# A change to a kernel

A Trainium2 kernel in Tile. Each change is traced through the code before it is run; then its result is given, and at the end why.

## The inputs

From the reference program:

~~~python
D_MODEL = 1024
BATCH = 1
SEQ = 256
DEPTH = 1
A_HEADS = 8
A_HEAD_DIM = 64
A_WIDTH = A_HEADS * A_HEAD_DIM
MOBA_BLOCK = 256
MOBA_TOPK = 3
MOBA_QCHUNK = 32
ROPE_THETA = 10000.0
B_HEADS = 4
B_HEAD_DIM = 128
B_WIDTH = B_HEADS * B_HEAD_DIM
MLSTM_CHUNK = 64
CONV_WIDTH = 4
D_FF = ((8 * D_MODEL + 3 * 256 - 1) // (3 * 256)) * 256
NORM_EPS = 1e-6
IN_SIZES = [A_WIDTH, A_WIDTH, A_WIDTH,
            2 * B_WIDTH,
            B_WIDTH, B_WIDTH,
            B_HEADS, B_HEADS,
            D_MODEL, D_MODEL]
IN_WIDTH = sum(IN_SIZES)
IN_SPLITS = [int(s) for s in np.cumsum(IN_SIZES)[:-1]]
DEPTH_2 = 2
CHUNK = 64
HEAD_DIM = 64
N_SELF_HEADS = 12
N_DIFF_HEADS = 6
N_MEM_HEADS = 4
N_MEM = 256
SELF_WIDTH = N_SELF_HEADS * HEAD_DIM
MEM_WIDTH = N_MEM_HEADS * HEAD_DIM
IN_WIDTH_2 = 3 * SELF_WIDTH + MEM_WIDTH
LEFT_CHUNKS = 8
BAND = (LEFT_CHUNKS + 1) * CHUNK
REL_CLIP = 128
N_REL = 2 * REL_CLIP + 1
Q_BLOCK = 128
D_FF_2 = 2816
EPS = 1e-6
NEG_INF = -1e30
N_MIXERS = 2
def setup_inputs(seed=0):
    out = dict(first_inputs(seed))
    for name, value in second_inputs(seed + 1).items():
        if name != "x":
            out[name + "_2"] = value
    return out
def setup_inputs(seed=0):
    import zlib
    import numpy as np
    out = dict(_drawn_inputs(seed))
    spreads = {}
    factors = {'norm_mix_g': 3.149,
     'b_igate': 64.0,
     'mlstm_norm_g': 6.111,
     'norm_ffn_g': 3.304,
     'ffn1_norm_2': 4.41,
     'mix_norm_2': 3.773,
     'mem_norm_2': 8.0,
     'mem_q_norm_2': 8.0,
     'mem_k_norm_2': 8.0,
     'a_q_norm_2': 8.0,
     'a_k_norm_2': 8.0,
     'a_rel_bias_2': 4.225,
     'b_q_norm_2': 8.0,
     'b_k_norm_2': 7.133,
     'b_lambda_k1_2': 5.093,
     'b_lambda_k2_2': 5.672,
     'b_subln_2': 51.632,
     'ffn2_norm_2': 5.145}
    for name, (base, spread) in spreads.items():
        noise = np.random.default_rng([zlib.crc32(name.encode()), seed]).standard_normal(out[name].shape)
        drawn = base * np.exp(spread * noise) if base else spread * noise
        out[name] = __import__('jax').numpy.asarray(drawn.astype(out[name].dtype))
    for name, factor in factors.items():
        out[name] = (out[name] * factor).astype(out[name].dtype)
    return out
~~~

## The kernel

This version passes the check below. Parts that the changes do not touch are left out, as marked.

~~~python
import math
from collections import deque
from contextlib import ExitStack
import concourse.bass as bass
import concourse.tile as tile
from concourse import mybir
from concourse._compat import with_exitstack
F32 = mybir.dt.float32
FR = mybir.dt.float32r
BF16 = mybir.dt.bfloat16
I32 = mybir.dt.int32
AF = mybir.ActivationFunctionType
ALU = mybir.AluOpType
AX = mybir.AxisListType
PSUM = bass.MemoryType.PSUM
EPS = 1e-6
LAMBDA_INIT = 0.8 - 0.6 * math.exp(-0.3)
NJ = 11
RAW_BUFS = 3
W_BUFS = 8
C_BUFS = 11
C2_BUFS = 10
SPLIT_AHEAD = 4
LOAD_AHEAD = 2
CRIT = 300
SPLIT_W = 512
C_ID, C_AI = 0, 128
C_INV = 256
C_N = 288
D_TRI, D_ONE, D_COS, D_SIN, D_CAUS, D_MLM, D_CHK = 0, 128, 256, 384, 512, 640, 768
D_N = 896
G_MIX1, G_FFN1B, G_F1, G_MX, G_MEM, G_F2 = 0, 8, 16, 32, 48, 64
G_CONV = 80
G_AQ, G_AK, G_MQ, G_MK, G_SUB = 112, 113, 114, 116, 118
G_FIN = 119
G_N = 127
R_GATE, R_MLG, R_BQ, R_BK, R_LAM, R_FIN = 0, 8, 520, 584, 648, 904
R_N = 1928
class Ready:
    def __init__(self):
        self.at = None
class Order:
    def __init__(self):
        self.now = 0.0
        self.tasks = []
    def ready(self, event, after):
        event.at = self.now + after
    def _due(self, wait):
        if isinstance(wait, float):
            return wait
        at = [e.at for e in wait]
        return math.inf if None in at else max(at, default=0.0)
    def spawn(self, task):
        self.tasks.append([task, self.now])
    def run(self):
        again = True
        while again:
            again = False
            for entry in list(self.tasks):
                if self._due(entry[1]) <= self.now:
                    again = True
                    wait = next(entry[0], None)
                    if wait is None:
                        self.tasks.remove(entry)
                    else:
                        entry[1] = wait if isinstance(wait, list) else self.now + wait
    def tick(self, cost):
        self.now += cost
        self.run()
    def until(self, *events):
        self.run()
        while self._due(events) > self.now:
            nxt = min([self._due(w) for _, w in self.tasks] + [self._due(events)])
            assert nxt < math.inf
            self.now = max(self.now, nxt)
            self.run()
    def finish(self):
        while self.tasks:
            self.now = max(self.now, min(self._due(w) for _, w in self.tasks))
            self.run()
# ... lines 81 to 96 left out
):
    nc = tc.nc
    pe, act, dve, pool = nc.tensor, nc.scalar, nc.vector, nc.gpsimd
    ctx.enter_context(tc.manual_schedule(engines={mybir.EngineType.PE}))
    side = Order()
    base = ctx.enter_context(tc.tile_pool(name="base", bufs=1))
    sm = ctx.enter_context(tc.tile_pool(name="sm", bufs=4))
    wp = ctx.enter_context(tc.tile_pool(name="wp", bufs=1))
    tmp = ctx.enter_context(tc.tile_pool(name="tmp", bufs=2))
    psg = ctx.enter_context(tc.tile_pool(name="psg", bufs=6, space=PSUM))
    pst = ctx.enter_context(tc.tile_pool(name="pst", bufs=2, space=PSUM))
    def bank():
        return psg.tile([128, 512], F32, tag="g", name="bank")
    def trbank():
        return pst.tile([128, 512], F32, tag="t", name="trbank")
    def mm(out, lhsT, rhs, start, stop):
        pe.matmul(out=out, lhsT=lhsT, rhs=rhs, start=start, stop=stop)
        n = rhs.free_size()
        side.now += n / 2400 if rhs.dtype != F32 else max(n, 128) / 600
    def flip(out, in_, identity=None):
        pe.transpose(out=out, in_=in_, identity=ident if identity is None else identity)
        side.now += 0.11
    def crit():
        return tc.high_priority(offset=CRIT)
    def small(n, name):
        return sm.tile([128, n], F32, tag=f"s{n}", name=name)
    h = [base.tile([128, 1024], F32, name=f"h{t}") for t in range(2)]
    cst = base.tile([128, C_N], F32, name="cst")
    gc = base.tile([128, G_N], F32, name="gc")
    for c in range(2):
        nc.sync.dma_start(out=h[0][:, 512 * c:512 * c + 512], in_=x[0:128, 512 * c:512 * c + 512])
    nc.scalar.dma_start(out=cst, in_=consts)
    nc.scalar.dma_start(out=gc, in_=cols)
    ident = cst[:, C_ID:C_ID + 128]
    anti = cst[:, C_AI:C_AI + 128]
    mhalf = base.tile([128, 16], F32, name="mhalf")
    pool.memset(mhalf, -0.5)
    act.activation(out=small(1, "warm"), in_=mhalf[:, 0:1], func=AF.Square)
    def row_bcast(tile_, lo, n):
        nc.sync.dma_start(out=tile_, in_=rows[0:1, lo:lo + n].to_broadcast([128, n]))
    stream = {"load": 0, "split": 0}
    raws, parts = {}, {}
    NP = weights.shape[0]
    def load_to(n):
        while stream["load"] < min(n, NP):
            i = stream["load"]
            r = wp.tile([128, 2048], F32, tag="raw", bufs=RAW_BUFS, name="raw")
            n_dma = 2 if i == 0 else 1
            for q in range(n_dma):
                w = 2048 // n_dma
                nc.sync.dma_start(out=r[:, w * q:w * q + w], in_=weights[i, :, w * q:w * q + w])
            if i == 1:
                nc.sync.dma_start(out=h[1], in_=x[128:256, :])
            raws[i] = r
            stream["load"] += 1
    def split(hi, lo, src):
        act.copy(out=hi, in_=src)
        dve.tensor_tensor(out=lo, in0=src, in1=hi.bitcast(F32), op=ALU.subtract)
    def split_to(n):
        while stream["split"] < min(n, 2 * NP):
            i, m = divmod(stream["split"], 2)
            load_to(i + 1 + LOAD_AHEAD)
            r = raws[i]
            hi = wp.tile([128, 1024], FR, tag="wh", bufs=W_BUFS, name="wh")
            lo = wp.tile([128, 1024], FR, tag="wl", bufs=W_BUFS, name="wl")
            for s in range(0, 1024, SPLIT_W):
                split(hi[:, s:s + SPLIT_W], lo[:, s:s + SPLIT_W], r[:, 1024 * m + s:1024 * m + s + SPLIT_W])
            parts[i, m] = (hi, lo)
            stream["split"] += 1
    def half(i, m, n):
        split_to(2 * i + m + 1 + SPLIT_AHEAD)
        hi, lo = parts[i, m]
        return hi.rearrange("p (k n) -> p k n", n=n), lo.rearrange("p (k n) -> p k n", n=n)
    def mm3(acc, xh, xl, wh, wl, first, last):
        mm(acc, xh, wh, first, False)
        mm(acc, xh, wl, False, False)
        mm(acc, xl, wh, False, last)
        side.run()
    def lin(u, pieces, k0=0):
# ... lines 176 to 186 left out
        return acc
    def power(dst, src, n):
        pool.tensor_tensor(out=dst, in0=src, in1=mhalf[:, 0:n], op=ALU.pow)
    def row_rstd(src, prescale=None):
        junk = tmp.tile([128, 1024], F32, tag="sc", bufs=1, name="junk")
        ss = small(1, "ss")
        act.activation(out=junk, in_=src, func=AF.Square, accum_out=ss)
        if prescale is not None:
            dve.tensor_scalar(out=ss, in0=ss, scalar1=prescale, scalar2=prescale, op0=ALU.mult, op1=ALU.mult)
        ms = small(1, "ms")
        dve.tensor_scalar(out=ms, in0=ss, scalar1=1.0 / 1024, scalar2=EPS, op0=ALU.mult, op1=ALU.add)
        r = sm.tile([128, 1], F32, tag="r", bufs=8, name="r")
        power(r, ms, 1)
        return r
    def scaled(src, by, by2=None):
        o = sm.tile([128, 1], F32, tag="rs", bufs=12, name="rs")
        if by2 is None:
            dve.tensor_scalar(out=o, in0=src, scalar1=by, scalar2=None, op0=ALU.mult)
        else:
            dve.tensor_scalar(out=o, in0=src, scalar1=by, scalar2=by2, op0=ALU.mult, op1=ALU.mult)
        return o
    def new_u(t, tag="u"):
        uh = base.tile([128, 8, 128], FR, tag=f"{tag}h{t}", name="uh")
        ul = base.tile([128, 8, 128], FR, tag=f"{tag}l{t}", name="ul")
        return uh, ul, []
    def put_T(u, k0, n, src, gains=None, gain1=None, keep=None):
# ... lines 213 to 217 left out
        hi, lo = uh[:, k0:k0 + n], ul[:, k0:k0 + n]
        if gains is not None:
            s = tmp.tile([128, 4, 128], F32, tag="uf", name="uf") if keep is None else keep[:, k0:k0 + n]
# ... lines 221 to 227 left out
        else:
            split(hi, lo, b3)
    def boundary(t, src, gains, wait=1.4, keep=None, after=None):
        u = new_u(t)
        ev = Ready()
        u[2].append(ev)
        def task():
            yield wait
            with crit():
                for c in range(2):
                    put_T(u, 4 * c, 4, src[:, 512 * c:512 * c + 512], gains=gains[:, 4 * c:4 * c + 4], keep=keep)
            side.ready(ev, 2.4)
            if after is not None:
                after()
        side.spawn(task())
        return u
    def gcol(lo):
        return gc[:, lo:lo + 8]
    def ffn(*args):
        with tc.tile_pool(name=f"ffn{args[0]}", bufs=2, reuse_waits="tile") as fp:
            ffn_body(fp, *args)
    def ffn_body(fp, p0, u, r, res_scale, finish, during=None):
        rh, r2 = [None, None], [None, None]
        accd = [None, None]
        hidT, hid_ready = {}, {}
        def gup(j):
            return (p0, p0 + 1) if j == 0 else (p0 + 3 * j - 1, p0 + 3 * j)
        def dnp(j):
            return p0 + (3 * j + 4 if j < NJ - 1 else 32)
        def gu(t, j):
            acc = lin(u[t], gup(j))
            ev = Ready()
            if j == 0:
                with crit():
                    rh[t], r2[t] = scaled(r[t], 0.5), scaled(r[t], r[t], 0.5)
            def task():
                with crit():
                    th = fp.tile([128, 256], F32, tag="th", name="th")
                    act.activation(out=th, in_=acc[:, 0:256], func=AF.Tanh, scale=rh[t])
                    dve.scalar_tensor_tensor(out=th, in0=th, scalar=1.0, in1=acc[:, 0:256], op0=ALU.add, op1=ALU.mult)
                    hd = fp.tile([128, 256], F32, tag="hid", name="hid")
                    dve.scalar_tensor_tensor(out=hd, in0=acc[:, 256:512], scalar=r2[t], in1=th, op0=ALU.mult, op1=ALU.mult)
                yield 4.0
                hh = fp.tile([128, 2, 128], FR, tag=f"hh{t}", name="hh")
                hl = fp.tile([128, 2, 128], FR, tag=f"hl{t}", name="hl")
                b = trbank()
                for i in range(2):
                    flip(b[:, 128 * i:128 * i + 128], hd[:, 128 * i:128 * i + 128])
                with crit():
                    split(hh, hl, b[:, 0:256].rearrange("p (k n) -> p k n", n=128))
                hidT[t, j] = hh, hl
                side.ready(ev, 1.3)
            hid_ready[t, j] = ev
            side.spawn(task())
            side.run()
        def dn(t, j, kts=(0, 1)):
            if accd[t] is None:
                accd[t] = [bank(), bank()]
            side.until(hid_ready[t, j])
            hh, hl = hidT[t, j]
            order = [(c, k) for c in range(2) for k in kts] if j == NJ - 1 else [(c, k) for k in kts for c in range(2)]
            for c, k in order:
                wh, wl = half(dnp(j), k, 512)
                mm3(accd[t][c], hh[:, k], hl[:, k], wh[:, c], wl[:, c], j == 0 and k == 0, j == NJ - 1 and k == 1)
        def fin(t):
            for c in range(2):
                sl = h[t][:, 512 * c:512 * c + 512]
                with crit():
                    dve.scalar_tensor_tensor(out=sl, in0=accd[t][c], scalar=res_scale, in1=sl, op0=ALU.mult, op1=ALU.add)
            finish(t)
        for j in range(NJ - 1):
            gu(0, j)
            if j:
                dn(0, j - 1)
            gu(1, j)
            if j:
                dn(1, j - 1)
            if during and j == 5:
                during()
        j = NJ - 1
# ... lines 308 to 313 left out
        dn(1, j - 1, (1,))
        dn(1, j)
        fin(1)
    def scores(mix, qT, kT, t, n, add, st):
        p = mix.tile([128, 2, 2, 256], F32, tag="p", bufs=2, name="p")
        sums = sm.tile([128, 2, 2], F32, tag="sums", name="sums")
        sb = [bank().rearrange("p (j n) -> p j n", j=2)[:, :, 0:n] for _ in range(2)]
        for j in range(2):
            for a in range(2):
                lo = 64 * a
                mm(sb[a][:, j], lhsT=qT[lo:lo + 64, j, 128 * t:128 * t + 128], rhs=kT[lo:lo + 64, j, 0:n],
                   start=True, stop=add is None)
            if add is not None:
                for a in range(2):
                    lhs, rhs, c0 = add
                    rr = rhs[2 * j + a] if isinstance(rhs, list) else rhs
                    mm(sb[a][:, j, c0:c0 + rr.shape[-1]], lhsT=lhs, rhs=rr, start=False, stop=True)
        for a in range(2):
            s = sb[a]
            nm = small(2, "nm")
            dve.tensor_reduce(out=nm, in_=s, axis=AX.X, op=ALU.max, negate=True)
            for j in range(2):
                act.activation(out=p[:, j, a, 0:n], in_=s[:, j], func=AF.Exp, bias=nm[:, j:j + 1],
                               accum_out=sums[:, j, a:a + 1])
        rs = sm.tile([128, 2, 2], F32, tag="rsum", bufs=10, name="rs")
        dve.reciprocal(out=rs, in_=sums)
        st["p"], st["rs"], st["n"] = p, rs, n
    def normalise(st):
        p, n = st["p"], st["n"]
        for j in range(2):
            for a in range(2):
                dve.tensor_scalar(out=p[:, j, a, 0:n], in0=p[:, j, a, 0:n], scalar1=st["rs"][:, j, a:a + 1], scalar2=None,
                                  op0=ALU.mult)
    def probs_T(dst, p, n):
        nb = n // 128
        blocks = [(a, kb) for a in range(p.shape[1]) for kb in range(nb)]
        for i0 in range(0, len(blocks), 4):
            b = trbank()
            part = blocks[i0:i0 + 4]
            for i, (a, kb) in enumerate(part):
                flip(b[:, 128 * i:128 * i + 128], p[:, a, 128 * kb:128 * kb + 128])
            act.copy(out=dst[:, i0:i0 + len(part)], in_=b[:, 0:128 * len(part)].rearrange("p (k n) -> p k n", n=128))
    def heads_out(u, k0, st, v):
        b = bank()
        nb = st["n"] // 128
        for a in range(4):
            lo, j = 64 * (a % 2), a // 2
            for kb in range(nb):
                mm(b[lo:lo + 64, 128 * j:128 * j + 128], lhsT=v(kb, a), rhs=st["pt"][:, a * nb + kb],
                   start=kb == 0, stop=kb == nb - 1)
        split(u[0][:, k0:k0 + 2], u[1][:, k0:k0 + 2], b[:, 0:256].rearrange("p (k n) -> p k n", n=128))
    def first_mix(p0):
        with tc.tile_pool(name="mix1", bufs=1, reuse_waits="tile") as mix:
            def big(name, shape=(128, 1024), dt=F32):
                return mix.tile(list(shape), dt, tag="c", bufs=C_BUFS, name=name)
            wg = mix.tile([128, 8, 8], F32, name="wg")
            nc.sync.dma_start(out=wg, in_=w_gates)
            gbias = mix.tile([128, 8], F32, name="gbias")
            row_bcast(gbias, R_GATE, 8)
            identb = mix.tile([128, 128], BF16, name="identb")
            caus = mix.tile([128, 128], BF16, name="caus")
            mlm = mix.tile([128, 128], BF16, name="mlm")
            c1 = mix.tile([128, 512], F32, name="c1")
            mlg = mix.tile([128, 512], F32, name="mlg")
            oh = mix.tile([128, 4, 128], F32, name="oh")
            def constants():
                nc.sync.dma_start(out=c1, in_=consts1[:, 0:512])
                masks = big("masks", (128, 256))
                nc.sync.dma_start(out=masks, in_=consts1[:, D_CAUS:D_CAUS + 256])
                row_bcast(mlg, R_MLG, 512)
                dve.tensor_copy(out=identb, in_=ident)
                dve.tensor_copy(out=caus, in_=masks[:, 0:128])
                dve.tensor_copy(out=mlm, in_=masks[:, 128:256])
                for i in range(4):
                    dve.tensor_copy(out=oh[0:4, i], in_=ident[0:4, i:i + 1].to_broadcast([4, 128]))
            def chain(*parts):
                for f, wait in parts:
                    f()
                    yield wait
            u, r, rh = [], [], []
            gT = mix.tile([128, 256], F32, tag="th", bufs=2, name="gT")
            gz = mix.tile([128, 2, 8], F32, name="gz")
# ... lines 396 to 398 left out
                def rstd(t=t):
                    r.append(row_rstd(h[t]))
                    rh.append(scaled(r[t], 0.5))
                u.append(boundary(t, h[t], gcol(G_MIX1), 0.0 if t == 0 else 6.0, uf[t], after=rstd))
            def gate_mm():
                for t in range(2):
                    gb = bank()
                    for k in range(8):
                        mm(gb[0:8, 0:128], wg[:, k], uf[t][:, k], k == 0, k == 7)
                    dve.tensor_copy(out=gT[0:8, 128 * t:128 * t + 128], in_=gb[0:8, 0:128])
            def gates0():
                b = trbank()
                for t in range(2):
                    flip(b[:, 8 * t:8 * t + 8], gT[0:8, 128 * t:128 * t + 128], ident[0:8, 0:8])
                for t in range(2):
                    dve.scalar_tensor_tensor(out=gz[:, t], in0=b[:, 8 * t:8 * t + 8], scalar=r[t], in1=gbias,
                                             op0=ALU.mult, op1=ALU.add)
            def g48(name):
                return mix.tile([128, 2, 4], F32, name=name)
# ... lines 418 to 420 left out
            Mrow = mix.tile([128, 256], F32, name="Mrow")
            arow = mix.tile([128, 256], F32, tag="th", bufs=2, name="arow")
# ... lines 423 to 435 left out
            def gates2():
                b = bank()
                tri, one = c1[:, D_TRI:D_TRI + 128], c1[:, D_ONE:D_ONE + 128]
                mm(b[:, 0:4], tri, logf[:, 0], True, True)
                mm(b[:, 4:8], tri, logf[:, 1], True, False)
                mm(b[:, 4:8], one, logf[:, 0], False, True)
                b3 = b[:, 0:8].rearrange("p (t n) -> p t n", t=2)
                dve.tensor_copy(out=Ft, in_=b3)
                dve.tensor_tensor(out=at, in0=ig, in1=Ft, op=ALU.subtract)
            def gates3():
                b = trbank()
                for t in range(2):
                    flip(b[0:4, 128 * t:128 * t + 128], at[:, t])
                dve.tensor_copy(out=arow[0:4], in_=b[0:4, 0:256])
                dve.tensor_tensor_scan(out=Mrow[0:4], data0=arow[0:4], data1=arow[0:4], initial=0.0,
                                       op0=ALU.max, op1=ALU.max)
            gates_ready = Ready()
            def gates4():
                b = trbank()
                for t in range(2):
                    flip(b[:, 4 * t:4 * t + 4], Mrow[0:4, 128 * t:128 * t + 128], ident[0:4, 0:4])
                dve.tensor_tensor(out=emt, in0=Ft, in1=b[:, 0:8].rearrange("p (t n) -> p t n", t=2), op=ALU.add)
                act.activation(out=emt, in_=emt, func=AF.Exp, scale=-1.0)
                side.ready(gates_ready, 0.5)
# ... lines 460 to 467 left out
            def conv(w, bl):
# ... lines 469 to 476 left out
                th = mix.tile([128, 256], F32, tag="th", bufs=2, name="th")
# ... lines 478 to 481 left out
            def ml_scores(hd):
# ... lines 483 to 490 left out
                e = mix.tile([128, 512], F32, tag="p", bufs=2, name="e")
                act.activation(out=e[:, 0:256], in_=eb[:, 0:256], func=AF.Exp, scale=-1.0, bias=at[:, 0, hd:hd + 1])
                act.activation(out=e[:, 256:384], in_=eb[:, 256:384], func=AF.Exp, scale=-1.0, bias=at[:, 1, hd:hd + 1])
                pt = mix.tile([128, 384], F32, tag="mpt", bufs=2, name="pt")
# ... lines 495 to 497 left out
            def ml_out(hd):
                if nd[0] is None:
                    nd[0] = big("nd", (128, 2, 4, 130))
                pt = ml.pop(hd)
                b = bank()
                mm(b[:, 0:129], pt[:, 0:128], V1[:, 0, hd, 0:129], True, True)
                mm(b[:, 130:259], pt[:, 128:256], V1[:, 0, hd, 0:129], True, False)
                mm(b[:, 130:259], pt[:, 256:384], V1[:, 1, hd, 0:129], False, True)
                act.copy(out=nd[0][:, :, hd, 0:129], in_=b[:, 0:260].rearrange("p (t n) -> p t n", t=2)[:, :, 0:129])
# ... lines 507 to 556 left out
            side.spawn(recurrence())
            qT, kT = [None], [None]
            qk_ready = [[Ready(), Ready()], [Ready(), Ready()]]
            va = [None]
# ... lines 561 to 563 left out
            stq = {}
            def at_scores(c, t):
                st = stq[c, t] = {}
                scores(mix, qT[0][:, 2 * c:2 * c + 2], kT[0][:, 2 * c:2 * c + 2], t, 128 * (t + 1),
                       (identb, caus, 128 * t), st)
                normalise(st)
            def at_T(c, t):
                st = stq[c, t]
                st["pt"] = mix.tile([128, 8, 128], F32, tag="pt", bufs=1, name="pt")
                probs_T(st["pt"], st["p"].rearrange("p j a n -> p (j a) n"), st["n"])
            def at_out(c, t):
                heads_out(yT[t], 2 * c, stq.pop((c, t)),
                          lambda kb, a: va[0][:, kb, 256 * c + 64 * a:256 * c + 64 * a + 64])
                side.ready(y_ready[t][c], 1.6)
            def attention():
                todo = [(c, t) for c in range(2) for t in range(2)]
                for i in range(len(todo) + 2):
                    if i < len(todo):
                        yield [qk_ready[w][t] for w in range(2) for t in range(todo[i][1] + 1)]
                        at_scores(*todo[i])
                    if i >= 2:
                        yield v_ready
                        at_out(*todo[i - 2])
                    if 1 <= i <= len(todo):
                        at_T(*todo[i - 1])
                    yield 5.0 if i < len(todo) else 2.0
            side.spawn(attention())
            def flip4(src):
                b = trbank()
                for i in range(4):
                    flip(b[:, 128 * i:128 * i + 128], src[:, 128 * i:128 * i + 128])
                return b.rearrange("p (k n) -> p k n", n=128)
            def ev_conv(w):
                zr = [Ready(), Ready()]
                def convs():
                    yield zr
                    for bl in range(4):
                        conv(w, bl)
                        yield 2.6
                side.spawn(convs())
                def f(t, acc):
                    z = tmp.tile([128, 512], F32, tag="z", name="z")
                    act.activation(out=z, in_=acc, func=AF.Copy, scale=r[t])
                    if t == 0:
                        pool.memset(zT[w][:, :, 0:3], 0.0)
                    def task():
                        yield 1.5
                        act.copy(out=zT[w][:, :, 3 + 128 * t:131 + 128 * t], in_=flip4(z))
                        side.ready(zr[t], 0.5)
                    side.spawn(task())
                return f
            def ev_vb(t, acc):
                if t == 0:
                    pool.memset(V1[:, :, :, 128:129], 1.0)
                act.activation(out=V1[:, t, :, 0:128], in_=acc.rearrange("p (a n) -> p a n", a=4), func=AF.Copy, scale=r[t])
                side.ready(V1_ready[t], 1.5)
            def ev_rope(w, dst, scale):
                def f(t, acc):
                    if dst[0] is None:
                        dst[0] = big("qkT", (128, 4, 256))
                    z = tmp.tile([128, 8, 64], F32, tag="z", name="z")
                    z2 = tmp.tile([128, 8, 64], F32, tag="sc", bufs=1, name="z2")
# ... lines 626 to 635 left out
                    def task():
                        yield 4.5
                        act.activation(out=dst[0][:, :, 128 * t:128 * t + 128], in_=flip4(z.rearrange("p a n -> p (a n)")),
                                       func=AF.Copy, scale=scale)
                        side.ready(qk_ready[w][t], 1.5)
                    side.spawn(task())
                return f
            def ev_va(t, acc):
                if va[0] is None:
                    va[0] = big("va", (128, 2, 512))
                act.activation(out=va[0][:, t], in_=acc, func=AF.Copy, scale=r[t])
                yT[t] = big("yh", (128, 8, 128), FR), big("yl", (128, 8, 128), FR), y_ready[t]
                side.ready(v_ready[t], 1.5)
            def ev_ob(t, acc):
                if gob[0] is None:
                    gob[0] = big("gob", (128, 2, 512))
                act.activation(out=gob[0][:, t], in_=acc, func=AF.Tanh, scale=rh[t])
                dve.scalar_tensor_tensor(out=gob[0][:, t], in0=gob[0][:, t], scalar=1.0, in1=mlg, op0=ALU.add, op1=ALU.mult)
                side.ready(gob_ready[t], 2.0)
            tg = {}
            def ev_gate(c):
                def f(t, acc):
                    if t == 0:
                        tg[c] = big("tg", (128, 2, 512))
                    act.activation(out=tg[c][:, t], in_=acc, func=AF.Tanh, scale=rh[t])
                return f
# ... lines 662 to 669 left out
            for c in range(2):
                for t in range(2):
# ... lines 672 to 675 left out
                    z = tmp.tile([128, 512], F32, tag="z", name="z")
# ... lines 677 to 679 left out
                    mT[t][2].append(ev)
                    def task(t=t, c=c, sl=sl, ev=ev):
                        yield 2.6
                        put_T(mT[t], 4 * c, 4, m[t][:, sl])
                        side.ready(ev, 1.6)
# ... lines 685 to 697 left out
    rope2 = base.tile([128, 2, 2, 2, 64], F32, name="rope2")
    lam = base.tile([128, 1], F32, name="lam")
    gqk = base.tile([128, 3], F32, name="gqk")
    subg = base.tile([128, 1], F32, name="subg")
    def second_params():
# ... lines 703 to 707 left out
        with tc.tile_pool(name="prm", bufs=1) as prm:
            gr = prm.tile([128, 384], F32, name="gr")
            row_bcast(gr, R_BQ, 384)
            pi = prm.tile([128, 2], I32, name="pi")
            nc.scalar.dma_start(out=pi, in_=positions.rearrange("o (t p) -> p (o t)", p=128),
                                allow_slow_non_contiguous=True)
            pf = prm.tile([128, 2], F32, name="pf")
            dve.tensor_copy(out=pf, in_=pi)
            lp = prm.tile([128, 2, 64], F32, name="lp")
            l4 = gr[:, 128:384].rearrange("p (a b n) -> p a b n", a=2, b=2)
            dve.tensor_tensor(out=lp, in0=l4[:, :, 0], in1=l4[:, :, 1], op=ALU.mult)
            ls = prm.tile([128, 2], F32, name="ls")
# ... lines 720 to 723 left out
            ang = prm.tile([128, 2, 32], F32, name="ang")
# ... lines 725 to 727 left out
            trig = prm.tile([128, 2, 2, 32], F32, name="trig")
            nt = prm.tile([128, 2, 32], F32, name="nt")
            MAGIC = 12582912.0
            PI = 3.1415925
# ... lines 732 to 757 left out
    def head_norm(z, n, w=64):
        v = z[:, 0:n]
        sc = tmp.tile([128, 1024], F32, tag="sc", bufs=1, name="sq")
        sq = sc[:, 0:n * w].rearrange("p (a n) -> p a n", n=w)
        act.activation(out=sq, in_=v, func=AF.Square)
        ms = small(8, "ms8")[:, 0:n]
        dve.tensor_reduce(out=ms, in_=sq, axis=AX.X, op=ALU.add)
        dve.tensor_scalar(out=ms, in0=ms, scalar1=1.0 / w, scalar2=EPS, op0=ALU.mult, op1=ALU.add)
        fac = small(8, "fac8")[:, 0:n]
        power(fac, ms, n)
        dve.tensor_tensor(out=v, in0=v, in1=fac.unsqueeze(2).to_broadcast([128, n, w]), op=ALU.mult)
    def second_mix(layer, p0, u, r):
        mix = mixes[layer]
        def big(name, shape=(128, 1024), dt=F32):
            return mix.tile(list(shape), dt, tag="c", bufs=C2_BUFS, name=name)
        if layer == 1:
            identb = mix.tile([128, 128], BF16, name="identb")
            chk = mix.tile([128, 128], BF16, name="chk")
            c1 = mix.tile([128, 128], F32, name="chkf")
            nc.scalar.dma_start(out=c1, in_=consts1[:, D_CHK:D_CHK + 128])
            dve.tensor_copy(out=identb, in_=ident)
            dve.tensor_copy(out=chk, in_=c1)
        qk, vt, qm = [None] * 3, [None, None], [None]
        o, oT, Tb = [None, None], [None, None], [None] * 3
        stq = {}
        qk_ready = [[Ready(), Ready()] for _ in range(3)]
        v_ready = [[Ready(), Ready()] for _ in range(2)]
        qm_ready = [Ready(), Ready()]
        o_ready = [[Ready() for _ in range(4)] for _ in range(2)]
        def load_T(c):
            Tb[c] = big("Tb", (128, 4, 256))
            src = bass.AP(rel.tensor, rel.offset + 4 * c * 384, [[1, 128], [384, 4], [1, 256]])
            nc.sync.dma_start(out=Tb[c], in_=src)
            pool.memset(Tb[c][64:128, :, 192:256], -1e30)
        def get_o(t):
            if o[t] is None:
                o[t] = big("o", (128, 768))
            return o[t]
        def get_oT(t):
            if oT[t] is None:
                oT[t] = big("oh", (128, 8, 128), FR), big("ol", (128, 8, 128), FR), o_ready[t]
            return oT[t]
        def flipped(z, n):
            b = trbank()
            zf = z.rearrange("p a n -> p (a n)")
            for i in range(n):
                flip(b[:, 128 * i:128 * i + 128], zf[:, 128 * i:128 * i + 128])
            return b[:, 0:128 * n].rearrange("p (k n) -> p k n", n=128)
        def ev_qk(c):
            def f(t, acc):
                if t == 0:
                    qk[c] = big("qkT", (128, 4, 256))
                    if layer == 0:
                        load_T(c)
                z = tmp.tile([128, 8, 64], F32, tag="z", name="z")
                act.activation(out=z, in_=acc.rearrange("p (a n) -> p a n", n=64), func=AF.Copy, scale=r[t])
                head_norm(z, 8)
                if layer == 1:
                    z2 = tmp.tile([128, 8, 64], F32, tag="sc", bufs=1, name="z2")
# ... lines 817 to 825 left out
                def task():
                    yield 9.0 if layer else 6.0
                    b3 = flipped(z, 4)
                    dst = qk[c][:, :, 128 * t:128 * t + 128]
                    if layer == 0:
                        act.activation(out=dst[:, 0:2], in_=b3[:, 0:2], func=AF.Copy, scale=gqk[:, 0:1])
                        act.copy(out=dst[:, 2:4], in_=b3[:, 2:4])
                    else:
                        act.copy(out=dst, in_=b3)
                    side.ready(qk_ready[c][t], 1.8)
                side.spawn(task())
            return f
        def at_scores(c, t):
            st = stq[c, t] = {}
            n = 128 * (t + 1)
            if layer == 0:
                add = (anti, [Tb[c][:, a, 128 - 128 * t:256] for a in range(4)], 0)
            else:
                add = (identb, chk, 128 * t)
            scores(mix, qk[c][:, 0:2], qk[c][:, 2:4], t, n, add, st)
            if layer == 0:
                normalise(st)
            else:
                p_, rs = st["p"], st["rs"]
                cc = small(2, "cc")
                dve.tensor_scalar(out=cc, in0=rs[:, :, 1], scalar1=lam, scalar2=None, op0=ALU.mult)
                for j in range(2):
                    dve.tensor_scalar(out=p_[:, j, 1, 0:n], in0=p_[:, j, 1, 0:n], scalar1=cc[:, j:j + 1], scalar2=None,
                                      op0=ALU.mult)
                    dve.scalar_tensor_tensor(out=p_[:, j, 0, 0:n], in0=p_[:, j, 0, 0:n], scalar=rs[:, j, 0:1],
                                             in1=p_[:, j, 1, 0:n], op0=ALU.mult, op1=ALU.subtract)
        def at_T(c, t):
            st = stq[c, t]
            heads = 4 - 2 * layer
            nb = heads * (t + 1)
            st["pt"] = mix.tile([128, nb, 128], F32, tag=f"pt{nb}", bufs=3, name="pt")
            p_ = st["p"]
            probs_T(st["pt"], p_.rearrange("p j a n -> p (j a) n") if layer == 0 else p_[:, :, 0], st["n"])
        def vslice(kb, lo, n):
            if lo < 512:
                return vt[0][:, kb, lo:lo + n]
            return vt[1][:, kb, lo - 512:lo - 512 + n]
        def at_out(c, t):
            st = stq.pop((c, t))
# ... lines 870 to 872 left out
            else:
# ... lines 874 to 876 left out
                for j in range(2):
                    for kb in range(nb):
                        mm(b[:, 128 * j:128 * j + 128], st["pt"][:, j * nb + kb], vslice(kb, 256 * c + 128 * j, 128),
                           kb == 0, kb == nb - 1)
                act.copy(out=ot, in_=b[:, 0:256])
        def subln(t, lo, n):
            head_norm(get_o(t)[:, 128 * lo:128 * (lo + n)].rearrange("p (a n) -> p a n", n=128), n, 128)
            yield 4.0
            put_T(get_oT(t), lo, n, o[t][:, 128 * lo:128 * (lo + n)], gain1=subg)
            for c in ((0, 1) if n == 4 else (2,)):
                side.ready(o_ready[t][c], 1.6)
        def mem_scores(t):
            st = stq["m", t] = {}
            scores(mix, qm[0], km["kT"], t, 256, None, st)
            normalise(st)
        def mem_T(t):
            st = stq["m", t]
            st["pt"] = mix.tile([128, 8, 128], F32, tag="pt8", bufs=3 if layer == 0 else 2, name="pt")
            probs_T(st["pt"], st["p"].rearrange("p j a n -> p (j a) n"), 256)
        def mem_out(t):
            heads_out(get_oT(t), 6, stq.pop(("m", t)), lambda kb, a: km["v"][:, kb, 64 * a:64 * a + 64])
            side.ready(o_ready[t][3], 1.6)
        def ev_v1qm(t, acc):
            if t == 0:
                vq = big("vq", (128, 4, 256))
                vt[1], qm[0] = vq[:, 0:2], vq[:, 2:4]
            act.activation(out=vt[1][:, t], in_=acc[:, 0:256], func=AF.Copy, scale=r[t])
            side.ready(v_ready[1][t], 1.5)
            z = tmp.tile([128, 8, 64], F32, tag="z", name="z")
            act.activation(out=z[:, 0:4], in_=acc[:, 256:512].rearrange("p (a n) -> p a n", n=64), func=AF.Copy, scale=r[t])
            head_norm(z, 4)
            def task():
                yield 5.0
                act.activation(out=qm[0][:, :, 128 * t:128 * t + 128], in_=flipped(z, 2), func=AF.Copy,
                               scale=gqk[:, 1 + layer:2 + layer])
                side.ready(qm_ready[t], 1.2)
            side.spawn(task())
        def ev_v0(t, acc):
            if t == 0:
                vt[0] = big("v0", (128, 2, 512))
            act.activation(out=vt[0][:, t], in_=acc, func=AF.Copy, scale=r[t])
            side.ready(v_ready[0][t], 1.3)
# ... lines 919 to 951 left out
        def late(t):
            yield v_ready[0][0:t + 1]
            for c in range(2):
                while (c, t) not in pt_ready:
                    yield 0.5
                yield [pt_ready[c, t]]
                at_out(c, t)
            if layer == 1:
                yield 1.0
                yield from subln(t, 0, 4)
# ... lines 962 to 980 left out
    def memory_prep(layer, mp):
        d = mems[layer] = {"u": [], "r": []}
        for t in range(2):
            ms = mp.tile([128, 1024], F32, tag="mem", bufs=2, name="mem")
            nc.scalar.dma_start(out=ms, in_=mem[128 * t:128 * t + 128, :])
            ev = Ready()
            u = mp.tile([128, 8, 128], FR, name=f"mh{t}"), mp.tile([128, 8, 128], FR, name=f"ml{t}"), [ev]
            def task(u=u, ms=ms, ev=ev, t=t):
                yield 6.0 + 12.0 * t
                for c in range(2):
                    put_T(u, 4 * c, 4, ms[:, 512 * c:512 * c + 512],
                          gains=gcol(G_MEM + 8 * layer)[:, 4 * c:4 * c + 4])
                    yield 2.0
                side.ready(ev, 1.5)
# ... lines 995 to 997 left out
    km = {"kT": base.tile([128, 2, 256], F32, name="kmT"), "v": base.tile([128, 2, 256], F32, name="vm")}
    def memory_kv(layer, p0):
        d = mems[layer]
        for t in range(2):
            acc = lin(d["u"][t], (p0, p0 + 1))
            act.activation(out=km["v"][:, t], in_=acc[:, 256:512], func=AF.Copy, scale=d["r"][t])
            z = tmp.tile([128, 8, 64], F32, tag="z", name="z")
            act.activation(out=z[:, 0:4], in_=acc[:, 0:256].rearrange("p (a n) -> p a n", n=64), func=AF.Copy, scale=d["r"][t])
            head_norm(z, 4)
            def task(z=z, t=t):
                yield 5.0
                zf = z.rearrange("p a n -> p (a n)")
                b = trbank()
                for i in range(2):
                    flip(b[:, 128 * i:128 * i + 128], zf[:, 128 * i:128 * i + 128])
                act.copy(out=km["kT"][:, :, 128 * t:128 * t + 128], in_=b[:, 0:256].rearrange("p (k n) -> p k n", n=128))
            side.spawn(task())
    P_FFN = 3 * NJ
# ... lines 1016 to 1022 left out
    with tc.tile_pool(name="fin", bufs=1) as fin:
        gf = fin.tile([128, 1024], F32, name="gf")
        row_bcast(gf, R_FIN, 1024)
        gfin = fin.tile([128, 8], F32, name="gfin")
        dve.tensor_tensor(out=gfin, in0=gcol(G_FIN), in1=gcol(G_F1), op=ALU.mult)
        def finish_first(t):
            nxt["r"][t] = sm.tile([128, 1], F32, tag="r", bufs=8, name="r")
            def residual():
                with crit():
                    rf = row_rstd(h[t])
                    dve.tensor_tensor(out=h[t], in0=h[t], in1=gf, op=ALU.mult)
                    r2 = row_rstd(h[t], prescale=rf)
                    dve.tensor_tensor(out=nxt["r"][t], in0=rf, in1=r2, op=ALU.mult)
                act.activation(out=h[t], in_=h[t], func=AF.Copy, scale=rf)
            nxt["u"][t] = boundary(t, h[t], gfin, after=residual)
        ffn(p, u, r, 1.0, finish_first, second_params)
    if probe:
        probe("block1", h)
    p += P_FFN
    def finish_into(g0):
        def f(t):
            nxt["u"][t] = boundary(t, h[t], gcol(g0))
            nxt["r"][t] = row_rstd(h[t])
        return f
    def finish_last(t):
        nc.sync.dma_start(out=out[128 * t:128 * t + 128, :], in_=h[t])
    for layer in range(2):
        with tc.tile_pool(name=f"memp{layer}", bufs=1, reuse_waits="tile") as mp:
            ffn(p, list(nxt["u"]), list(nxt["r"]), 0.5, finish_into(G_MX + 8 * layer),
                lambda: memory_prep(layer, mp))
            if probe:
# ... lines 1054 to 1056 left out
        with tc.tile_pool(name=f"mix2_{layer}", bufs=1, reuse_waits="tile") as mixp:
            mixes[layer] = mixp
            u, r = second_mix(layer, p, nxt["u"], nxt["r"])
        if probe:
            probe(f"mix2_{layer}", h)
        p += 16
        ffn(p, u, r, 0.5, finish_into(G_F1 + 8) if layer == 0 else finish_last)
        p += P_FFN
    side.finish()
    assert p == NP
def _layout(inputs):
    import numpy as np
    A = {k: np.asarray(v) for k, v in inputs.items()}
    f32 = np.float32
    def kxn(w, cols):
        w = w[:, cols]
        k = w.shape[0] // 512
        return list(w.reshape(k, 4, 128, 512).transpose(0, 2, 1, 3).reshape(k, 128, 2048))
    def ffn(wg, wu, wd):
        gu = []
        for j in range(NJ):
            s = slice(256 * j, 256 * j + 256)
            gu.append(kxn(np.concatenate([wg[:, s], wu[:, s]], axis=1), slice(None)))
        dn = [wd[256 * j:256 * j + 256].reshape(2, 128, 1024).transpose(1, 0, 2).reshape(128, 2048) for j in range(NJ)]
        o = gu[0] + gu[1]
        for j in range(NJ - 2):
            o += [dn[j]] + gu[j + 2]
        return o + [dn[NJ - 2], dn[NJ - 1]]
# ... lines 1085 to 1093 left out
    F = A["w_gate_up"].shape[2] // 2
    pieces += ffn(A["w_gate_up"][0][:, :F], A["w_gate_up"][0][:, F:], A["w_down"][0])
    for l in range(2):
        pieces += ffn(A["ffn1_w_gate_2"][l], A["ffn1_w_up_2"][l], A["ffn1_w_down_2"][l])
        pieces += kxn(A["w_mem_kv_2"][l], slice(None))
        w = A["w_in_2"][l]
        for c in range(3):
            pieces += kxn(np.concatenate([w[:, 256 * c:256 * c + 256], w[:, 768 + 256 * c:1024 + 256 * c]], axis=1),
                          slice(None))
        pieces += kxn(w, slice(2048, 2560)) + kxn(w, slice(1536, 2048))
        for c in range(2):
            pieces += kxn(A["w_out_2"][l], slice(512 * c, 512 * c + 512))
        pieces += ffn(A["ffn2_w_gate_2"][l], A["ffn2_w_up_2"][l], A["ffn2_w_down_2"][l])
    weights = np.stack(pieces)
    w_gates = np.ascontiguousarray(w_in[:, 3584:3592].reshape(8, 128, 8).transpose(1, 0, 2))
    i = np.arange(128)
    consts = np.zeros((128, C_N), f32)
    consts[:, C_ID:C_ID + 128] = np.eye(128)
    consts[:, C_AI:C_AI + 128] = np.eye(128)[::-1]
    consts[:, C_INV:C_INV + 32] = f32(1.0) / np.power(f32(10000.0), np.arange(0, 64, 2, dtype=f32) / f32(64))
    consts1 = np.zeros((128, D_N), f32)
    consts1[:, D_TRI:D_TRI + 128] = i[:, None] <= i[None, :]
    consts1[:, D_ONE:D_ONE + 128] = 1.0
    consts1[:, D_CAUS:D_CAUS + 128] = np.where(i[None, :] > i[:, None], -1e30, 0.0)
    consts1[:, D_MLM:D_MLM + 128] = np.where(i[:, None] > i[None, :], 1e30, 0.0)
    consts1[:, D_CHK:D_CHK + 128] = np.where((i[:, None] < 64) & (i[None, :] >= 64), -1e30, 0.0)
    inv = np.power(f32(10000.0), -np.arange(32, dtype=f32) / f32(32)).astype(f32)
    ang = (np.arange(256, dtype=f32)[:, None] * inv[None, :]).astype(np.float64)
    cos = np.cos(ang).astype(f32).reshape(2, 128, 32)
    sin = np.sin(ang).astype(f32).reshape(2, 128, 32)
    for t in range(2):
        consts1[:, D_COS + 64 * t:D_COS + 64 * t + 64] = np.concatenate([cos[t], cos[t]], axis=1)
        consts1[:, D_SIN + 64 * t:D_SIN + 64 * t + 64] = np.concatenate([-sin[t], sin[t]], axis=1)
    def col(v):
        return v.reshape(-1, 128).T
    def twice(v):
        return np.concatenate([v, v])[:, None]
    conv = A["conv_w"][0].reshape(4, 8, 128).transpose(2, 1, 0).reshape(128, 32)
    cols = np.concatenate(
        [col(A["norm_mix_g"][0]), col(A["norm_ffn_g"][0])]
        + [col(A[n][l]) for n in ("ffn1_norm_2", "mix_norm_2", "mem_norm_2", "ffn2_norm_2") for l in range(2)]
        + [conv, twice(A["a_q_norm_2"][0]), twice(A["a_k_norm_2"][0])]
        + [twice(A["mem_q_norm_2"][l]) for l in range(2)] + [twice(A["mem_k_norm_2"][l]) for l in range(2)]
        + [A["b_subln_2"][0][:, None], col(A["norm_final_g"])], axis=1)
    rows = np.concatenate(
        [A["b_igate"][0], A["b_fgate"][0], A["mlstm_norm_g"][0], A["b_q_norm_2"][0], A["b_k_norm_2"][0],
         A["b_lambda_q1_2"][0], A["b_lambda_k1_2"][0], A["b_lambda_q2_2"][0], A["b_lambda_k2_2"][0],
         A["norm_final_g"]])[None, :]
    rb = A["a_rel_bias_2"][0]
    rel = np.concatenate([np.repeat(rb[:, 256:257], 127, axis=1), rb[:, ::-1]], axis=1)
    return {
        "x": A["x"][0], "mem": A["mem_2"][0], "positions": A["positions_2"], "weights": weights, "w_gates": w_gates,
        "consts": consts, "consts1": consts1, "cols": cols, "rows": rows, "rel": rel,
    }
def kernel(**inputs):
# ... lines 1149 to 1152 left out
    from concourse.bass_utils import run_bass_kernel_spmd as _run
    nc = _bacc.Bacc("TRN2", target_bir_lowering=False, num_devices=1)
    arrays, args = {}, []
    for name, a in _layout(inputs).items():
        a = _np.ascontiguousarray(a)
        arrays[f"in_{name}_dram"] = a
        args.append(nc.dram_tensor(f"in_{name}_dram", a.shape, _mybir.dt.from_np(a.dtype), kind="ExternalInput").ap())
    out = nc.dram_tensor("out_0_dram", (256, 1024), _mybir.dt.from_np(_np.dtype("float32")), kind="ExternalOutput").ap()
# ... lines 1161 to 1165 left out
~~~

## The check

Each version is built for the chip and then run in the instruction-level simulator with its race detector on. The run must end, and the outputs must be finite and agree with the reference within bounds. A version can fail by a data race, a semaphore race, a deadlock, NaN or inf, wrong values, a read of memory that it has not written, or a refusal by the build. The simulator fills memory that was never written with NaN and refuses most reads of bytes that still belong to an earlier tile. Tile gives a tile its slot at its first write; tiles of one tag take their slots in the order in which the code first writes them, while other ready work may be reordered; a deadlock over slots is found when the kernel is built.

## Change 1, to the kernel above

~~~diff
--- before.py
+++ after.py
@@ -24,9 +24,8 @@
 LOAD_AHEAD = 2
 CRIT = 300
 SPLIT_W = 512
-C_ID, C_AI = 0, 128
-C_INV = 256
-C_N = 288
+C_ID, C_INV = 0, 128
+C_N = 160
 D_TRI, D_ONE, D_COS, D_SIN, D_CAUS, D_MLM, D_CHK = 0, 128, 256, 384, 512, 640, 768
 D_N = 896
 G_MIX1, G_FFN1B, G_F1, G_MX, G_MEM, G_F2 = 0, 8, 16, 32, 48, 64
@@ -128,7 +127,6 @@
     nc.scalar.dma_start(out=cst, in_=consts)
     nc.scalar.dma_start(out=gc, in_=cols)
     ident = cst[:, C_ID:C_ID + 128]
-    anti = cst[:, C_AI:C_AI + 128]
     mhalf = base.tile([128, 16], F32, name="mhalf")
     pool.memset(mhalf, -0.5)
     act.activation(out=small(1, "warm"), in_=mhalf[:, 0:1], func=AF.Square)
@@ -290,11 +288,17 @@
                 wh, wl = half(dnp(j), k, 512)
                 mm3(accd[t][c], hh[:, k], hl[:, k], wh[:, c], wl[:, c], j == 0 and k == 0, j == NJ - 1 and k == 1)
         def fin(t):
-            for c in range(2):
-                sl = h[t][:, 512 * c:512 * c + 512]
+            last = finish is None
+            w = 256 if last and t else 512
+            for lo in range(0, 1024, w):
+                sl = h[t][:, lo:lo + w]
                 with crit():
-                    dve.scalar_tensor_tensor(out=sl, in0=accd[t][c], scalar=res_scale, in1=sl, op0=ALU.mult, op1=ALU.add)
-            finish(t)
+                    dve.scalar_tensor_tensor(out=sl, in0=accd[t][lo // 512][:, lo % 512:lo % 512 + w], scalar=res_scale,
+                                             in1=sl, op0=ALU.mult, op1=ALU.add)
+                if last:
+                    nc.sync.dma_start(out=out[128 * t:128 * t + 128, lo:lo + w], in_=sl)
+            if not last:
+                finish(t)
         for j in range(NJ - 1):
             gu(0, j)
             if j:
@@ -314,7 +318,7 @@
         dn(1, j - 1, (1,))
         dn(1, j)
         fin(1)
-    def scores(mix, qT, kT, t, n, add, st):
+    def scores(mix, qT, kT, t, n, st, mask=None, bias=None):
         p = mix.tile([128, 2, 2, 256], F32, tag="p", bufs=2, name="p")
         sums = sm.tile([128, 2, 2], F32, tag="sums", name="sums")
         sb = [bank().rearrange("p (j n) -> p j n", j=2)[:, :, 0:n] for _ in range(2)]
@@ -322,14 +326,15 @@
             for a in range(2):
                 lo = 64 * a
                 mm(sb[a][:, j], lhsT=qT[lo:lo + 64, j, 128 * t:128 * t + 128], rhs=kT[lo:lo + 64, j, 0:n],
-                   start=True, stop=add is None)
-            if add is not None:
+                   start=True, stop=mask is None)
+            if mask is not None:
                 for a in range(2):
-                    lhs, rhs, c0 = add
-                    rr = rhs[2 * j + a] if isinstance(rhs, list) else rhs
-                    mm(sb[a][:, j, c0:c0 + rr.shape[-1]], lhsT=lhs, rhs=rr, start=False, stop=True)
+                    mm(sb[a][:, j, n - 128:n], lhsT=mask[0], rhs=mask[1], start=False, stop=True)
         for a in range(2):
             s = sb[a]
+            if bias is not None:
+                s = p[:, :, a, 0:n]
+                dve.tensor_tensor(out=s, in0=sb[a], in1=bias.rearrange("p (j a) n -> p j a n", a=2)[:, :, a], op=ALU.add)
             nm = small(2, "nm")
             dve.tensor_reduce(out=nm, in_=s, axis=AX.X, op=ALU.max, negate=True)
             for j in range(2):
@@ -564,8 +569,8 @@
             stq = {}
             def at_scores(c, t):
                 st = stq[c, t] = {}
-                scores(mix, qT[0][:, 2 * c:2 * c + 2], kT[0][:, 2 * c:2 * c + 2], t, 128 * (t + 1),
-                       (identb, caus, 128 * t), st)
+                scores(mix, qT[0][:, 2 * c:2 * c + 2], kT[0][:, 2 * c:2 * c + 2], t, 128 * (t + 1), st,
+                       mask=(identb, caus))
                 normalise(st)
             def at_T(c, t):
                 st = stq[c, t]
@@ -786,9 +791,9 @@
         o_ready = [[Ready() for _ in range(4)] for _ in range(2)]
         def load_T(c):
             Tb[c] = big("Tb", (128, 4, 256))
-            src = bass.AP(rel.tensor, rel.offset + 4 * c * 384, [[1, 128], [384, 4], [1, 256]])
+            src = bass.AP(rel.tensor, rel.offset + 4 * c * 384 + 127, [[-1, 128], [384, 4], [1, 256]])
             nc.sync.dma_start(out=Tb[c], in_=src)
-            pool.memset(Tb[c][64:128, :, 192:256], -1e30)
+            pool.memset(Tb[c][0:64, :, 192:256], -1e30)
         def get_o(t):
             if o[t] is None:
                 o[t] = big("o", (128, 768))
@@ -839,10 +844,10 @@
             st = stq[c, t] = {}
             n = 128 * (t + 1)
             if layer == 0:
-                add = (anti, [Tb[c][:, a, 128 - 128 * t:256] for a in range(4)], 0)
+                how = dict(bias=Tb[c][:, :, 128 - 128 * t:256])
             else:
-                add = (identb, chk, 128 * t)
-            scores(mix, qk[c][:, 0:2], qk[c][:, 2:4], t, n, add, st)
+                how = dict(mask=(identb, chk))
+            scores(mix, qk[c][:, 0:2], qk[c][:, 2:4], t, n, st, **how)
             if layer == 0:
                 normalise(st)
             else:
@@ -887,7 +892,7 @@
                 side.ready(o_ready[t][c], 1.6)
         def mem_scores(t):
             st = stq["m", t] = {}
-            scores(mix, qm[0], km["kT"], t, 256, None, st)
+            scores(mix, qm[0], km["kT"], t, 256, st)
             normalise(st)
         def mem_T(t):
             st = stq["m", t]
@@ -1044,8 +1049,6 @@
             nxt["u"][t] = boundary(t, h[t], gcol(g0))
             nxt["r"][t] = row_rstd(h[t])
         return f
-    def finish_last(t):
-        nc.sync.dma_start(out=out[128 * t:128 * t + 128, :], in_=h[t])
     for layer in range(2):
         with tc.tile_pool(name=f"memp{layer}", bufs=1, reuse_waits="tile") as mp:
             ffn(p, list(nxt["u"]), list(nxt["r"]), 0.5, finish_into(G_MX + 8 * layer),
@@ -1060,7 +1063,7 @@
         if probe:
             probe(f"mix2_{layer}", h)
         p += 16
-        ffn(p, u, r, 0.5, finish_into(G_F1 + 8) if layer == 0 else finish_last)
+        ffn(p, u, r, 0.5, finish_into(G_F1 + 8) if layer == 0 else None)
         p += P_FFN
     side.finish()
     assert p == NP
@@ -1109,7 +1112,6 @@
     i = np.arange(128)
     consts = np.zeros((128, C_N), f32)
     consts[:, C_ID:C_ID + 128] = np.eye(128)
-    consts[:, C_AI:C_AI + 128] = np.eye(128)[::-1]
     consts[:, C_INV:C_INV + 32] = f32(1.0) / np.power(f32(10000.0), np.arange(0, 64, 2, dtype=f32) / f32(64))
     consts1 = np.zeros((128, D_N), f32)
     consts1[:, D_TRI:D_TRI + 128] = i[:, None] <= i[None, :]
~~~

### Trace

1. The hunks, in order.
 - Constants: `C_AI` goes, `C_INV` moves from 256 to 128, and `C_N` goes from 288 to 160. The `cst` tile narrows and the `anti` view is removed.
 - `fin`: evacuation in widths of 512 or 256, with output DMAs inside the loop when `finish is None`.
 - `scores`: signature `(mix, qT, kT, t, n, st, mask=None, bias=None)`. The mask matmul has fixed columns, and the new bias is a DVE add from PSUM into `p`.
 - First-mix `at_scores`: passes `mask=(identb, caus)`.
 - `load_T`: the DRAM source has partition step -1 and offset +127, and the memset moves to partitions 0:64.
 - Second-mix `at_scores` and `mem_scores`: new call forms.
 - `finish_last` is removed and the last ffn gets `None`.
 - `_layout`: the anti-identity write goes.

2. Constants. `consts = np.zeros((128, C_N), f32)` gives 160 columns: the identity fills 0:128 and `C_INV:C_INV + 32` fills 128:160. The DRAM tensor takes its shape from the array, and `cst` is `[128, C_N]`, so `nc.scalar.dma_start(out=cst, in_=consts)` matches. `ident` is still 0:128. The reader of the inverse frequencies lies in the left-out part of second_params, so its spelling cannot be judged. In the printed code `anti` was used only in the old `add` tuple, which the diff replaces.

3. `fin`, by numbers. For a middle ffn, `finish` is a function, so `last` is False and w = 512. The pass lo = 0 reads `accd[t][0][:, 0:512]` and lo = 512 reads `accd[t][1][:, 0:512]`, then `finish(t)`. For the last ffn with t = 0, w = 512 and each half is followed by a DMA to `out[0:128, lo:lo+512]`. With t = 1, w = 256 and lo = 0, 256, 512, 768. The bank index lo // 512 is 0, 0, 1, 1 and the offset lo % 512 is 0, 256, 0, 256. All 1024 columns are covered once.

4. Does `out` inside `fin` name the DRAM output? `mm` and `flip` have their own parameters called out, but `fin` and `ffn_body` assign no `out` in the printed lines, so the name resolves to the enclosing one that `finish_last` used. `ffn(p, u, r, 0.5, None)` binds `finish=None` through `*args`, and `during` stays None. The call of `fin(0)` is in the left-out lines of ffn_body. `fin(1)` follows `dn(1, j)`, which ends both accumulators. The new DMA reads `sl` right after the DVE write of the same tile, and Tile sets the semaphore for that read after write. The six output ranges are disjoint, so they need no mutual order.

5. `load_T` values. The old tile held Tb[p, a, x] = rel[4c+a, p+x], and the anti matmul gave query i the row 127-i: rel[4c+a, 127-i+x]. The new source at offset 4c·384 + 127 with `[-1, 128]` gives Tb[i, a, x] = rel[4c+a, 127-i+x], the same values directly. For i = 0, x = 255 the index is 382; for i = 127, x = 0 it is 0. `rel` has 127 + 257 = 384 columns. For c = 2, a = 3 the highest flat index is 3072 + 1152 + 382 = 4606, below 12·384 = 4608. The lowest for c = 0 is 0. No access leaves the tensor.

6. Is a backward step on a DMA source legal? It is on the DRAM side, and the innermost dimension `[1, 256]` is still contiguous, so each run is 1 KiB. The destination is the whole `Tb[c]` with partitions in dim 0. The Trainium skill's DMA rules on partition steps bind the SBUF side of a DMA, where this one is an ordinary tile. It says nothing on negative DRAM steps; no printed line refuses one. This stays a small builder risk rather than a finding.

7. The mask region. The old memset covered rows 64:128, which after the reversal were queries 0:64. The new `Tb[c][0:64, :, 192:256]` is queries 0:64 directly. For t = 0 the view is columns 128:256, so columns 192:256 are keys 64:128. For t = 1 it is 0:256 and those columns are keys 192:256, hidden from queries 128:192. Both are the chunk mask. The memset overlaps the DMA's bytes in one tile, so Tile orders it after the DMA.

8. Shapes of the bias add. `Tb[c][:, :, 128 - 128 * t:256]` is [128, 4, n], with n = 128 or 256. `"p (j a) n -> p j a n"` with a = 2 maps head 2j + a, which agrees with the old `rhs[2 * j + a]`. Slicing `[:, :, a]` leaves [128, 2, n]. `sb[a]` is [128, 2, n] and `p[:, :, a, 0:n]` is [128, 2, n]. The DVE operation has one PSUM input and one SBUF input, which stays inside the PSUM page's limit of one PSUM tensor input for a VectorE instruction. The output is fp32 in SBUF. Both SBUF operands start at partition 0.

9. In-place exponent. With bias, `s` is `p[:, :, a, 0:n]`. `tensor_reduce` reads it along X into two values, then ACT reads `s[:, j]` and writes `p[:, j, a, 0:n]`, the identical addresses in the identical order, so no element is overwritten before its own read. The two values of a take disjoint slices, and j = 0 does not touch j = 1. The second layer's mask path keeps `s = sb[a]`. The masked scores are near -1e30 and their exponents are 0; each query also sees at least its own chunk, so the sum is positive.

10. PSUM groups. With a bias, `mask is None` makes each QK matmul `start=True, stop=True`. In bank a, the start for j = 1 clears written bits but not data, and nothing accumulates into j = 0 later. With a mask, the matmul adds at n - 128 = 128t, the old c0, immediately after its own j start and before the next j. `caus` and `chk` are 128 wide. Memory scores have neither and stop at once.

11. Could the earlier first write of `p` form a slot cycle? Tag p has two buffers. Scores i needs a slot of this tag; `attention` shows the transposes that free the tile of i - 2 issued in `at_T` before scores i, but there the `e` tiles of `ml_scores` take slots of tag p too; the second layer's scheduling loop is left out. Before the change the exponent already needed that same slot before a bank could be released. Now the DVE add needs it, and it releases the bank sooner. `Tb` passes from PE readers to DVE readers at the same call point, and the four anti matmuls are gone, so PE waits for nothing new.

12. Call sites: the three printed calls pass `st` sixth, two of them with keywords after it, which the signature accepts.

13. Weighing: values, masks, bounds, groups and output coverage all agree with the former version. The riskiest new access is the backward DRAM read in `load_T`, closed by its index range 0 to 4606 and its match with the anti product. The forecast is that the check is met, with residual doubt on the builder's treatment of step -1 and on the hidden use of `C_INV`.

Verdict before the run: it passes the check (chance of passing: 85 in 100).

### Result

The version was refused by the build.

~~~text
ValueError: I-5577: neuron-cc cannot compile the DMA traced at kernel.py:795. Its source access pattern on in_rel_dram is [[-1, 128], [384, 4], [1, 256]] ([step, count] in elements, after Bass reshaped it to match the other side), starting at element 127. Dim 0 has a step of -1, and only a later dim may step backwards through DRAM. Issue one DMA for each step of dim 0, or copy in forward order and reorder afterwards (a matmul with a flipped identity reverses the partitions of finite values).
  line 1165, in kernel: r = _run(nc, [arrays], core_ids=[0])
~~~

## Trying a fix

The message refuses the DMA at line 795, `nc.sync.dma_start(out=Tb[c], in_=src)` in `load_T`. Its source starts at element 127, so c = 0, and dim 0 has step -1 with count 128. The changed `src` line set this off: it moved the anti matmul's row reversal into the DMA, while the old pattern stepped dim 0 by +1. Step 6 of the trace saw the backward step but dismissed it as a small builder risk. A repair must supply Tb[i, a, x] = rel[4c+a, 127-i+x] with a forward dim 0. One DMA per query would take 384 copies, and a flipped matmul would bring back `anti`. `_layout` already reverses `rb`, so it can lay the 128 windows out by query. No other printed pattern steps backwards.

~~~diff
--- before.py
+++ after.py
@@ -792,6 +792,5 @@
         def load_T(c):
             Tb[c] = big("Tb", (128, 4, 256))
-            src = bass.AP(rel.tensor, rel.offset + 4 * c * 384 + 127, [[-1, 128], [384, 4], [1, 256]])
-            nc.sync.dma_start(out=Tb[c], in_=src)
+            nc.sync.dma_start(out=Tb[c], in_=rel[:, 4 * c:4 * c + 4, :])
             pool.memset(Tb[c][0:64, :, 192:256], -1e30)
         def get_o(t):
@@ -1144,4 +1143,5 @@
     rb = A["a_rel_bias_2"][0]
     rel = np.concatenate([np.repeat(rb[:, 256:257], 127, axis=1), rb[:, ::-1]], axis=1)
+    rel = np.stack([rel[:, 127 - q:383 - q] for q in range(128)])
     return {
         "x": A["x"][0], "mem": A["mem_2"][0], "positions": A["positions_2"], "weights": weights, "w_gates": w_gates,
~~~

`rel` becomes [128, 12, 256], and query q holds columns 127-q to 382-q, all inside the 384. The source `rel[:, 4 * c:4 * c + 4, :]` is [128, 4, 256] with only forward steps, matching `Tb[c]`; the memset and the bias add stay as they are. The DRAM input grows to 1.5 MiB, while SBUF use is unchanged. The remaining risks are a left-out line that relies on the old shape of `rel`, and a later fault that the refusal hid. Chance of passing: 86 in 100.

The patched version passed the check.

The run confirms that the reordered host table and the forward read of `rel` build and agree with the reference; the patched version was not run on a chip. The patch cures the fault for the check, since the DMA with the backward dim 0 is gone. The change stays whole: `anti` is not restored. The price is a DRAM input of 128·12·256 elements in place of 12·384.

## Why change 1 failed

The deciding rule comes from the build's message: in a DMA's source pattern through DRAM, a backward step is allowed in a later dim but not in dim 0. An index range inside the tensor does not lift it.

Before the change the pattern was `[[1, 128], [384, 4], [1, 256]]`, and the matmul with `anti` reversed the rows afterwards, so this DMA did not step backwards.

On a chip. The build refuses this version, so no program exists and nothing reaches a chip.

The trace in hindsight. Step 6 went wrong. It asked about the backward step, then closed it with "no printed line refuses one" and "This stays a small builder risk rather than a finding". The lack of a printed refusal was taken for permission. It also leaned on the contiguous innermost run, which says nothing about dim 0.

The pattern itself was printed, with -1 in its first pair. With the builder's rule known, that pair decides the case. The printed code also gave a hint: the earlier version read the rows forward and spent matmuls with `anti` on reversing them.

Step 5 has correct arithmetic: 3072 + 1152 + 382 = 4606, below 4608. Step 13 repeats that range, but lets matching values and bounds close the access, although it keeps a doubt about the step of -1. Its other doubt, the hidden use of `C_INV`, did not come true: the patched version leaves those constants as the change set them, and it passed.

To carry over. When a change gives a DMA a new access pattern through DRAM, check the sign of that pattern's dim 0 step as well as its range and values: the build refuses a DMA whose dim 0 steps backwards through DRAM.
